# A change to a kernel

A Trainium2 kernel in Tile. Each change is traced through the code before it is run; then its result is given, and at the end why.

## The inputs

From the reference program:

~~~python
D_MODEL = 1024
BATCH = 1
SEQ = 512
DEPTH = 2
N_MEM = 256
EPS = 1e-6
NEG_INF = -1e30
HEAD_DIM = 64
ROPE_DIM = HEAD_DIM // 4
ROPE_THETA = 500000.0
A_HEADS = 8
A_WIDTH = A_HEADS * HEAD_DIM
MOBA_BLOCK = 256
MOBA_TOPK = 3
MOBA_QCHUNK = 32
B_GROUPS = 8
B_WIDTH = B_GROUPS * HEAD_DIM
GMLP_CHUNK = 128
GLA_HEADS = 4
GLA_DK = (D_MODEL // 2) // GLA_HEADS
GLA_DV = D_MODEL // GLA_HEADS
GLA_LOWRANK = 16
GLA_TAU = 16.0
GLA_CHUNK = 64
X_HEADS = 4
X_HEAD_DIM = D_MODEL // X_HEADS
D_FF = -(-8 * D_MODEL // (3 * 256)) * 256
EV_IN = 3 * A_WIDTH + 2 * B_WIDTH
OD_IN = 2 * GLA_HEADS * GLA_DK + 2 * GLA_HEADS * GLA_DV
kernel_name = 'hybrid_moba_gmlp_gla_trunk'
~~~

The reference program's inputs, by name, type and shape:

~~~text
x: float32 [1, 512, 1024]
mem: float32 [1, 256, 1024]
positions: int32 [1, 512]
norm_mix: float32 [2, 1024]
norm_mem_q: float32 [2, 1024]
norm_mem_kv: float32 [2, 1024]
norm_ffn: float32 [2, 1024]
ev_w_in: float32 [1, 1024, 2560]
ev_q_gain: float32 [1, 64]
ev_k_gain: float32 [1, 64]
ev_w_s: float32 [1, 8, 128, 128]
ev_b_s: float32 [1, 8, 128]
ev_ln_g: float32 [1, 8, 64]
ev_ln_b: float32 [1, 8, 64]
ev_w_out: float32 [1, 1024, 1024]
od_w_in: float32 [1, 1024, 3072]
od_w_g1: float32 [1, 1024, 16]
od_w_g2: float32 [1, 16, 512]
od_b_g: float32 [1, 512]
od_o_gain: float32 [1, 4, 256]
od_w_out: float32 [1, 1024, 1024]
xa_w_q: float32 [2, 1024, 1024]
xa_w_kv: float32 [2, 1024, 2048]
xa_q_gain: float32 [2, 256]
xa_k_gain: float32 [2, 256]
xa_w_out: float32 [2, 1024, 1024]
ffn_w_gu: float32 [2, 1024, 5632]
ffn_w_down: float32 [2, 2816, 1024]
~~~

## The kernel

This version passes the check below. Parts that the changes do not touch are left out, as marked.

~~~python
from collections import deque
from contextlib import ExitStack
from decimal import Decimal
import concourse.bass as bass
import concourse.tile as tile
from concourse import mybir
from concourse._compat import with_exitstack
F32 = mybir.dt.float32
F32R = mybir.dt.float32r
BF16 = mybir.dt.bfloat16
I32 = mybir.dt.int32
AF = mybir.ActivationFunctionType
ALU = mybir.AluOpType
AX = mybir.AxisListType
PSUM = bass.MemoryType.PSUM
P = 128
T = 512
NT = T // P
D = 1024
KD = D // P
MEM = 256
FF = 2816
EPS = 1e-6
INV_FREQ = [1.0, 0.1939227432012558, 0.03760603070259094, 0.007292664609849453,
            0.0014142135623842478, 0.00027424818836152554, 5.3182957344688475e-05,
            1.0313385246263351e-05]
TWO_PI_LO = 6.283185
def _inv_two_pi_pieces(n=6, bits=12):
    pi = Decimal("3.14159265358979323846264338327950288419716939937510")
    rest = int((Decimal(1) / (2 * pi)) * (Decimal(2) ** 120))
    out, pos = [], 120
    for _ in range(n):
        top = rest.bit_length()
        sh = max(top - bits, 0)
        hi = rest >> sh
        out.append(float(hi) * 2.0 ** (sh - pos))
        rest -= hi << sh
    return out
class Slots:
    def __init__(self, pool, n):
        self.pool, self.free_list = pool, deque(range(n))
        self.owner, self.count = {}, 0
    def get(self, shape=(P, T), dtype=F32):
        i = self.free_list.popleft()
        self.count += 1
        t = self.pool.tile(list(shape), dtype, tag=f"slot{i}", name=f"slot{i}_{self.count}")
        self.owner[id(t)] = (i, t)
        return t
    def free(self, *ts):
        for t in ts:
            i, _ = self.owner.pop(id(t))
            self.free_list.append(i)
@with_exitstack
def trunk(ctx: ExitStack, tc: tile.TileContext, io, out):
    nc = tc.nc
    V, A, G, PE = nc.vector, nc.scalar, nc.gpsimd, nc.tensor
    cp = ctx.enter_context(tc.tile_pool(name="const", bufs=1))
    wp = ctx.enter_context(tc.tile_pool(name="wts", bufs=3))
    tp = ctx.enter_context(tc.tile_pool(name="tmp", bufs=5))
    sp = ctx.enter_context(tc.tile_pool(name="small", bufs=8))
    pm = ctx.enter_context(tc.tile_pool(name="pmm", bufs=4, space=PSUM))
    pa = ctx.enter_context(tc.tile_pool(name="patt", bufs=2, space=PSUM))
    slp = ctx.enter_context(tc.tile_pool(name="slots", bufs=1))
    sl = Slots(slp, NSLOTS)
    def ps_mm():
        return pm.tile([P, T], F32, tag="mm", name="ps_mm")
    def ps_s():
        return pa.tile([P, T], F32, tag="s", name="ps_s")
    def ps_t():
        return pa.tile([P, T], F32, tag="t", name="ps_t")
    banks = {"m": ps_mm, "s": ps_s, "t": ps_t}
    def tmp(dtype=F32, tag="tmp", bufs=TMP):
        return tp.tile([P, T], dtype, tag=tag, name=tag, bufs=bufs)
    def small(n, dtype=F32, bufs=8):
        return sp.tile([P, n], dtype, tag=f"s{n}", name=f"s{n}", bufs=bufs)
    def split(h, l, src, scale=None):
        if scale is None:
            A.activation(h, src, AF.Copy)
            V.tensor_tensor(l, src, h.bitcast(F32), ALU.subtract)
        else:
            A.activation(h, src, AF.Copy, scale=scale)
            V.scalar_tensor_tensor(l, src, scale, h.bitcast(F32), ALU.mult, ALU.subtract)
    def split_slots(src, scale=None):
        h, l = sl.get(dtype=F32R), sl.get(dtype=F32R)
        split(h, l, src, scale)
        return h, l
    def load_w(ap, shape):
        raw = wp.tile(shape, F32, tag="raw", name="raw", bufs=NRAW)
        nc.sync.dma_start(raw, ap)
        return split_w(raw, shape)
    def split_w(raw, shape):
        h = wp.tile(shape, F32R, tag="wh", name="wh", bufs=NWH)
        l = wp.tile(shape, F32R, tag="wl", name="wl", bufs=NWL)
        split(h, l, raw)
        return h, l
    def mm3(ps, ah, al, bh, bl, start, stop):
        PE.matmul(ps, ah, bh, start=start, stop=False)
        PE.matmul(ps, ah, bl, start=False, stop=False)
        PE.matmul(ps, al, bh, start=False, stop=stop)
    def transpose(ps, src):
        PE.transpose(ps, src, ident)
    def rsqrt_cols(src, n, scale):
        m = small(n)
        V.tensor_scalar(m, src, scale, EPS, ALU.mult, ALU.add)
        r = small(n)
        G.tensor_tensor(r, m, mhalf[:, :n], ALU.pow)
        return r
    ident = cp.tile([P, P], F32, name="ident")
# ... lines 109 to 111 left out
    ones = cp.tile([P, 1], F32, name="ones")
    V.memset(ones, 1.0)
    ones_r = cp.tile([P, P], F32R, name="ones_r")
    V.tensor_scalar(ones_r, ident, 0.0, 1.0, ALU.mult, ALU.add)
    mhalf = cp.tile([P, 16], F32, name="mhalf")
    V.memset(mhalf, -0.5)
    rows_a = cp.tile([16, P], F32, name="rows_a")
    nc.scalar.dma_start(rows_a, io["norm_mix"].rearrange("l (k p) -> (l k) p", p=P))
    x_t = [[sl.get(), sl.get()] for _ in range(NT)]
    first = io["ev_w_in"][0].rearrange("(k p) c -> p k c", p=P)[:, 0:2, 2048:2048 + T]
    first_w = wp.tile([P, 2, T], F32, tag="raw", name="raw", bufs=NRAW)
# ... lines 123 to 127 left out
    rows = cp.tile([P, P], F32, name="rows")
    r0 = {}
    n = 0
    with tc.issue_after(made.ins):
# ... lines 132 to 148 left out
        pos_i = cp.tile([P, NT], I32, name="pos_i")
        nc.gpsimd.dma_start(pos_i, io["positions"].rearrange("b (t p) -> p (b t)", p=P))
        rgain = cp.tile([P, 2, 16], F32, name="rgain")
        nc.gpsimd.dma_start(rgain[:, 0, :], io["ev_q_gain"][0:1, 0:16].to_broadcast([P, 16]))
        params = nc.gpsimd.dma_start(rgain[:, 1, :], io["ev_k_gain"][0:1, 0:16].to_broadcast([P, 16]))
    pca = cp.tile([P, 16], F32, name="pca")
    ps = ps_t()
    PE.transpose(ps[:, :16], rows_a, ident[:16, :16])
    V.tensor_copy(pca, ps[:, :16])
    pc = cp.tile([P, nrow], F32, name="pc")
    def pcol(name, i):
        if name == "norm_mix":
            return pca[:, i:i + 1]
        return pc[:, r0[name] + i:r0[name] + i + 1]
# ... lines 163 to 165 left out
    ss4 = cp.tile([P, NT, 2], F32, name="ss4")
    def squares(hf):
        for t in range(NT):
            j = tmp()
            A.activation(j, x_t[t][hf], AF.Square, accum_out=ss4[:, t, hf:hf + 1])
    squares(0)
    for k in range(KD):
        ps = banks[XP[k]]()
# ... lines 174 to 184 left out
    def rb_of(rcol):
# ... lines 186 to 191 left out
        ps = ps_t()
        PE.matmul(ps, ones_r, dh, start=True, stop=False)
        PE.matmul(ps, ones_r, dl, start=False, stop=True)
        rb = tp.tile([P, T], F32, tag="rb", name="rb", bufs=1)
        A.activation(rb, ps, AF.Copy)
        return rb
    def col_sums(ps, src):
        for t in range(NT):
            PE.matmul(ps[:, t:t + 1], src[:, t * P:(t + 1) * P], ones, start=True, stop=True)
# ... lines 201 to 206 left out
    nm = Norm()
    nm.h, nm.l, nm.rcol, nm.rb = hH, hL, rcol, rb
    def prep(nm, m, gcol):
        h, l = split_slots(xT[m], gcol)
        nm.h.append(h)
        nm.l.append(l)
        sum_squares(nm, m)
    def sum_squares(nm, m):
        if m == 0:
            nm.acc = sl.get()
            A.activation(nm.acc, xT[m], AF.Square)
        else:
            sq = tmp()
            A.activation(sq, xT[m], AF.Square)
            V.tensor_tensor(nm.acc, nm.acc, sq, ALU.add)
    def prep7(nm, m, gcol):
        y = sl.get((P, 2, MEM))
        yf = y.rearrange("p a b -> p (a b)")
        A.activation(yf, xT[m], AF.Copy, scale=gcol)
        nm.y.append(y)
        if len(nm.y) == 2:
            blocks7(nm, *nm.y)
            nm.y = []
    def blocks7(nm, y0, y1):
        first = len(nm.ops) % 2 == 0
        h, l = [[sl.get((P, 2, MEM), F32R) for _ in range(3)] for _ in range(2)]
        split(h[0][:, 0, :], l[0][:, 0, :], y0[:, 0, :])
        e = sl.get((P, 2, MEM))
        V.tensor_tensor(e[:, 0, :], y0[:, 1, :], y1[:, 1, :], ALU.subtract)
        V.tensor_tensor(e[:, 1, :], e[:, 0, :], y0[:, 0, :], ALU.subtract)
        if first:
            nm.e4 = sl.get((P, 2, MEM))
        V.tensor_tensor(nm.e4[:, 0 if first else 1, :], y1[:, 0, :], e[:, 1, :], ALU.add)
        V.tensor_tensor(y0[:, 1, :], y0[:, 0, :], y0[:, 1, :], ALU.subtract)
        split(h[1], l[1], y1)
        split(h[0][:, 1, :], l[0][:, 1, :], y0[:, 1, :])
        split(h[2], l[2], e)
        sl.free(y0, y1, e)
        op = {"A11": (h[0], l[0], 0), "S3": (h[0], l[0], 1), "A12": (h[1], l[1], 0), "A22": (h[1], l[1], 1),
              "S1": (h[2], l[2], 0), "S2": (h[2], l[2], 1)}
        nm.ops.append(op)
        nm.slots += h + l
        if not first:
            h4, l4 = sl.get((P, 2, MEM), F32R), sl.get((P, 2, MEM), F32R)
            split(h4, l4, nm.e4)
            sl.free(nm.e4)
            nm.slots += [h4, l4]
            for i in range(2):
                nm.ops[-2 + i]["S4"] = (h4, l4, i)
    def finish(nm, row=True):
        ps = ps_t()
        col_sums(ps, nm.acc)
        sl.free(nm.acc)
        nm.rcol = rsqrt_cols(ps[:, :NT], NT, 1.0 / D)
        if row:
            nm.rb = rb_of(nm.rcol)
    def new_norm():
        nm = Norm()
        nm.h, nm.l = [], []
        nm.y, nm.ops, nm.slots = [], [], []
        return nm
    def free_norm(nm):
        sl.free(*nm.h)
        sl.free(*nm.l)
    def wview(w):
        return w.rearrange("(k p) c -> p k c", p=P)
    def ws_tile(wv, c0, bh, bl, k0=0):
        nk = len(bh)
        wh, wl = load_w(wv[:, k0:k0 + nk, c0:c0 + P], [P, nk, P])
        ps = ps_mm()
        for k in range(nk):
            mm3(ps, wh[:, k, :], wl[:, k, :], bh[k], bl[k], k == 0, k == nk - 1)
        return ps
    def gemm_as(load, ah, al, ntok, evac):
        nk = len(ah)
        pss = [ps_mm() for _ in range(ntok)]
        for kc in range(nk // 2):
            wh, wl = load(kc)
            for t in range(ntok):
                for kk in range(2):
                    k = kc * 2 + kk
                    st, sp_ = k == 0, k == nk - 1
                    a, b = ah[k][:, t * P:(t + 1) * P], al[k][:, t * P:(t + 1) * P]
                    PE.matmul(pss[t], a, wh[:, kk, :], start=st, stop=False)
                    PE.matmul(pss[t], b, wh[:, kk, :], start=False, stop=False)
                    PE.matmul(pss[t], a, wl[:, kk, :], start=False, stop=sp_)
                if kc == nk // 2 - 1:
                    evac(t, pss[t])
    def as_loader(wv, c0, k0=0):
        def load(kc):
            return load_w(wv[:, k0 + 2 * kc:k0 + 2 * kc + 2, c0:c0 + T], [P, 2, T])
        return load
    def mm7(wv, c0, c1, w, ops, sink, tick):
        n2 = len(ops) // 2
        def block(kh, c, p):
            return wv[:, 4 * p + kh:4 * p + kh + 3:2, c:c + w]
        def load(kh, c, p):
            raw = wp.tile([P, 2, T], F32, tag="raw", name="raw", bufs=NRAW)
            nc.sync.dma_start(raw[:, :, 0:w], block(kh, c, p))
            return raw
        def new_hl():
            return (wp.tile([P, 2, T], F32R, tag="wh", name="wh", bufs=NWH),
                    wp.tile([P, 2, T], F32R, tag="wl", name="wl", bufs=NWL))
        q = []
        for p in range(n2):
            q.append([sl.get(), sl.get()])
            for i in range(2):
                k = 4 * p + 2 * i
                nc.sync.dma_start(q[p][i][:, 0:w], wv[:, k, c1:c1 + w])
                nc.gpsimd.dma_start(q[p][i][:, 0:w], wv[:, k, c0:c0 + w], accum_op=ALU.add)
        pa_, pc_, pb_ = [[banks[g]() for _ in range(2)] for g in "mst"]
        def raw_block(kh, c):
            def get(p):
                raw = load(kh, c, p)
                h, l = new_hl()
                split(h[:, :, 0:w], l[:, :, 0:w], raw[:, :, 0:w])
                return h, l
            return get
        def chain_sum(kh=None, c=None):
            def get(p):
                h, l = new_hl()
                for i in range(2):
                    split(h[:, i, 0:w], l[:, i, 0:w], q[p][i][:, 0:w])
                    if kh is not None:
                        nc.gpsimd.dma_start(q[p][i][:, 0:w], wv[:, 4 * p + kh + 2 * i, c:c + w],
                                            accum_op=ALU.add)
                if kh is None:
                    sl.free(*q[p])
                return h, l
            return get
        b12 = []
        for p in range(n2):
            b12.append(wp.tile([P, 2, T], F32, tag="b12", name="b12", bufs=2))
            nc.sync.dma_start(b12[p][:, :, 0:w], block(0, c1, p))
            nc.gpsimd.dma_start(b12[p][:, :, 0:w], block(1, c1, p), accum_op=ALU.add)
        def t3(p):
            h, l = new_hl()
            split(h[:, :, 0:w], l[:, :, 0:w], b12[p][:, :, 0:w])
            return h, l
        def product(acc, first, get, name, end):
            for p in range(n2):
                h, l = get(p)
                tick()
                for i in range(2):
                    oh, ol, j = ops[2 * p + i][name]
                    st, sp_ = first and p == 0 and i == 0, p == n2 - 1 and i == 1
                    for t in range(2):
                        o = acc[t][:, 0:w]
                        ah, al = oh[:, j, t * P:(t + 1) * P], ol[:, j, t * P:(t + 1) * P]
                        PE.matmul(o, ah, h[:, i, 0:w], start=st, stop=False, skip_group_check=True)
                        PE.matmul(o, al, h[:, i, 0:w], start=False, stop=False, skip_group_check=True)
                        PE.matmul(o, ah, l[:, i, 0:w], start=False, stop=sp_, skip_group_check=True)
                        if sp_:
                            sink(end, t, o)
        product(pa_, True, raw_block(0, c0), "A11", "m")
        product(pb_, True, raw_block(1, c0), "A12", "b")
        product(pc_, True, chain_sum(1, c1), "S1", "q")
        product(pc_, False, raw_block(1, c1), "S4", "c")
        product(pa_, False, chain_sum(1, c0), "S2", "u")
        product(pa_, False, t3, "S3", "v")
        product(pa_, False, chain_sum(), "A22", "a")
    def mem_prep(l):
        mh, ml, rss = [], [], []
        ss = [small(2), small(2)]
        for hf in range(2):
            r = [sl.get(), sl.get()]
            for mt in range(2):
                nc.sync.dma_start(r[mt], io["mem"][0, mt * P:(mt + 1) * P, hf * T:(hf + 1) * T])
            for mt in range(2):
                j = sl.get()
                A.activation(j, r[mt], AF.Square, accum_out=ss[mt][:, hf:hf + 1])
                sl.free(j)
            for k2 in range(2):
                ps = ps_s()
                for kk in range(2):
                    k = 2 * k2 + kk
                    for mt in range(2):
                        transpose(ps[:, kk * MEM + mt * P:kk * MEM + (mt + 1) * P],
                                  r[mt][:, k * P:(k + 1) * P])
                h, l_ = sl.get((P, 2, MEM), F32R), sl.get((P, 2, MEM), F32R)
                for kk in range(2):
                    split(h[:, kk, :], l_[:, kk, :], ps[:, kk * MEM:(kk + 1) * MEM],
                          pcol("norm_mem_kv", l * KD + 4 * hf + 2 * k2 + kk))
                mh.append(h)
                ml.append(l_)
            sl.free(*r)
        for mt in range(2):
            s1 = small(1)
            V.tensor_tensor(s1, ss[mt][:, 0:1], ss[mt][:, 1:2], ALU.add)
            rs = cp.tile([P, 1], F32, name=f"rs{l}{mt}")
            V.tensor_copy(rs, rsqrt_cols(s1, 1, 1.0 / D))
            r2 = cp.tile([P, 1], F32, name=f"rs2{l}{mt}")
            V.scalar_tensor_tensor(r2, rs, 1.0 / 256, rs, ALU.mult, ALU.mult)
            rss.append((rs, r2))
        return mh, ml, rss
    def kv_proj(l, mh, ml, rss):
        wv = wview(io["xa_w_kv"][l])
        ah = [mh[k // 2][:, k % 2, :] for k in range(KD)]
        al = [ml[k // 2][:, k % 2, :] for k in range(KD)]
        kh, kl = [], []
        vh = [[None, None], [None, None]]
        vl = [[None, None], [None, None]]
        def keys(half):
            kn = [None, None]
            def evac_k(mt, ps):
# ... lines 412 to 420 left out
                for hh in range(2):
                    V.tensor_scalar(kn[mt][:, hh * MEM:(hh + 1) * MEM], ps[:, hh * MEM:(hh + 1) * MEM],
                                    r[:, hh:hh + 1], None, ALU.mult)
            gemm_as(as_loader(wv, half * T), ah, al, 2, evac_k)
            return kn
        def turn(kn):
            for hh in range(2):
                ps = banks[KV_TURN[l]]()
                for dt in range(2):
                    for mt in range(2):
                        transpose(ps[:, dt * MEM + mt * P:dt * MEM + (mt + 1) * P],
                                  kn[mt][:, hh * MEM + dt * P:hh * MEM + (dt + 1) * P])
                h, l_ = sl.get((P, 2, MEM), F32R), sl.get((P, 2, MEM), F32R)
                for dt in range(2):
                    split(h[:, dt, :], l_[:, dt, :], ps[:, dt * MEM:(dt + 1) * MEM], gkq[l][:, dt:dt + 1])
                kh.append(h)
                kl.append(l_)
            sl.free(*kn)
        def values(half):
            def evac_v(mt, ps):
                vh[mt][half], vl[mt][half] = split_slots(ps, rss[mt][0])
            gemm_as(as_loader(wv, D + half * T), ah, al, 2, evac_v)
        kn = []
        for stage in ("K0", "K1", "T0", "V0", "T1", "V1"):
# ... lines 445 to 455 left out
    def drain(g):
        for last in g:
            pass
        return last
    def out_part(w, k0, ch, cl, done=None):
        for m2 in range(KD // 2):
            out_tiles(wview(w), k0, ch, cl, m2, done)
    def out_tiles(wv, k0, ch, cl, m2, done):
        nk = len(ch)
        wh, wl = load_w(wv[:, k0:k0 + nk, m2 * 2 * P:(m2 + 1) * 2 * P], [P, nk, 2 * P])
        for mm in range(2):
            m = 2 * m2 + mm
            ms = slice(mm * P, (mm + 1) * P)
            ps = ps_mm()
            for k in range(nk):
                mm3(ps, wh[:, k, ms], wl[:, k, ms], ch[k], cl[k], k == 0, k == nk - 1)
            V.tensor_tensor(xT[m], ps, xT[m], ALU.add)
            if done is not None:
                done(m)
    def out_last(w, k0, ch, cl, nm, gname, l, seven=False):
        make = prep7 if seven else prep
        out_part(w, k0, ch, cl, lambda m: make(nm, m, pcol(gname, l * KD + m)))
        if not seven:
            finish(nm)
    wv = wview(io["ev_w_in"][0])
    conH, conL = [None] * 8, [None] * 8
    ps = ps_t()
    PE.transpose(ps[:, :nrow], rows[:nrow, :], ident[:nrow, :nrow])
    V.tensor_copy(pc, ps[:, :nrow])
    colq = cp.tile([P, 1], F32, name="colq")
# ... lines 486 to 489 left out
    for l in range(2):
        g = cp.tile([P, 2], F32, name=f"gkq{l}")
# ... lines 492 to 494 left out
    ang = cp.tile([P, 1, NT, 8], F32, name="ang")
    posf = cp.tile([P, NT], F32, name="posf")
# ... lines 497 to 500 left out
    NP_ = len(pieces)
    parts = cp.tile([P, 2, NT * 8], F32R, name="parts")
# ... lines 503 to 505 left out
    NR = 2 * NT * 8
# ... lines 507 to 511 left out
    prodr = sl.get((P, NP_, NR))
    def frac(dst, src, ti, tr):
        V.tensor_copy(ti, src)
        V.tensor_copy(tr, ti)
        V.tensor_tensor(dst, src, tr, ALU.subtract)
    frac(prod, prod, prodi, prodr)
    rev = cp.tile([P, 2, NT * 8], F32, name="rev")
    V.tensor_reduce(rev[:, 0, :], prod.rearrange("p i (a n) -> p n (i a)", a=2), AX.X, ALU.add)
    sl.free(prod, prodi, prodr)
    ri = cp.tile([P, 2 * NT * 8], I32, name="ri")
    rr = cp.tile([P, 2 * NT * 8], F32, name="rr")
# ... lines 523 to 526 left out
    sc = cp.tile([P, 2, NT, 8], F32, name="sc")
    A.activation(sc.rearrange("p a t j -> p a (t j)"), rev, AF.Sin, scale=TWO_PI_LO)
    tab = cp.tile([P, 2, NT, 4, 8], F32, name="tab")
# ... lines 530 to 537 left out
    def qk_group(g):
        view = wv[:, :, 0:1024].rearrange("p k (s c) -> p k s c", s=2)
        qn = [None] * NT
        def load(kc):
            return load_w4(view[:, 2 * kc:2 * kc + 2, :, g * 256:(g + 1) * 256])
        def load_w4(ap):
            raw = wp.tile([P, 2, T], F32, tag="raw", name="raw", bufs=NRAW)
            for kk in range(2):
                nc.sync.dma_start(raw[:, kk, :].rearrange("p (s c) -> p s c", s=2), ap[:, kk])
            return split_w(raw, [P, 2, T])
# ... lines 548 to 562 left out
                def bc(ap, n):
                    return ap.unsqueeze(1).to_broadcast([P, 4, n])
# ... lines 565 to 572 left out
    def qk_turn(qn, new_ps):
        res = []
        for b in range(4):
            ps = new_ps()
            for t in range(NT):
                transpose(ps[:, t * P:(t + 1) * P], qn[t][:, b * P:(b + 1) * P])
            res.append(split_slots(ps, colq if b < 2 else None))
        sl.free(*qn)
        return res
    def moba_pair(j, qk):
        for pr in (j % 2,):
# ... lines 584 to 586 left out
            for par in range(2):
# ... lines 588 to 617 left out
                for gi, grp in enumerate(((0,), (1, 3), (2,))):
# ... lines 619 to 627 left out
                    if gi < 3:
                        hl = wp.tile([P, 2, T], F32R, tag="b12", name="b12", bufs=2)
# ... lines 630 to 652 left out
    maskneg = cp.tile([P, P], BF16, name="maskneg")
    identb = cp.tile([P, P], BF16, name="identb")
    V.tensor_copy(identb, ident)
    mz = sp.tile([P, P], F32, tag="cm", name="mz", bufs=1)
# ... lines 657 to 662 left out
    uT, qn, qk, st = [], {}, {}, {}
    def gating_rows():
        lng, lnb = sl.get(), sl.get()
        with tc.issue_after(params.ins):
            gating_row_loads(lng, lnb)
        st["ln"] = lng, lnb
    def gating_row_loads(lng, lnb):
        nc.gpsimd.dma_start(lng, io["ev_ln_g"].rearrange("l g d -> l (g d)").to_broadcast([P, T]))
        nc.gpsimd.dma_start(lnb, io["ev_ln_b"].rearrange("l g d -> l (g d)").to_broadcast([P, T]))
# ... lines 672 to 716 left out
    def gating_u(m):
        ps = ws_tile(wv, 1536 + m * P, nm.h, nm.l)
        u = sl.get()
        V.tensor_tensor(u, ps, nm.rb, ALU.mult)
        A.activation(u, u, AF.Gelu)
        uT.append(u)
# ... lines 723 to 747 left out
    def values():
        def evac(t, ps):
            vP[t] = [sl.get(dtype=F32R), sl.get(dtype=F32R)]
            for hf in range(2):
                src = ps[:, hf * MEM:(hf + 1) * MEM].rearrange("p (r e c) -> p r e c", r=2, e=2)
                dst = vP[t][hf].rearrange("p (r b c) -> p r b c", r=2, b=4)
                for e in range(2):
                    split(dst[:, :, 3 * e, :], dst[:, :, 1 + e, :], src[:, :, e, :], nm.rcol[:, t:t + 1])
        gemm_as(as_loader(wv, 1024), nm.h, nm.l, NT, evac)
    def run(token):
        if token == "rows":
            gating_rows()
        elif token == "ws":
            gating_weights()
        elif token == "pv":
            gating_v()
        elif token[0] == "u":
            gating_u(int(token[1]))
        elif token[0] == "x":
            mix(int(token[1]))
        elif token == "v":
            values()
        elif token[0] == "q":
            qn[int(token[1])] = qk_group(int(token[1]))
        elif token[0] == "t":
            qk[int(token[1])] = qk_turn(qn[int(token[1])], banks[token[2]])
        elif token[0] == "a":
            moba_pair(int(token[1]), qk[int(token[1]) // 2])
        elif token == "free":
            free_norm(nm)
        elif token == "mem":
            st["kv"] = kv_proj(0, *mem_prep(0))
        elif token == "k":
            st["kvout"] = next(st["kv"])
        elif token == "out":
            out_part(io["ev_w_out"][0], 4, conH[4:], conL[4:])
            sl.free(*conH[4:])
            sl.free(*conL[4:])
# ... lines 786 to 790 left out
    nm = new_norm()
# ... lines 792 to 794 left out
    def cross(l, nm, kv):
        kh, kl, vh, vl = kv
        wv = wview(io["xa_w_q"][l])
        r2 = None
        oH, oL = [], []
        for hd in range(4):
            qH, qL = [], []
            acc = sl.get()
            for dt in range(2):
# ... lines 804 to 807 left out
                if dt == 0:
                    A.activation(acc, ps, AF.Square)
                else:
                    sq = tmp()
                    A.activation(sq, ps, AF.Square)
                    V.tensor_tensor(acc, acc, sq, ALU.add)
            if hd == 3:
                free_norm(nm)
            if r2 is None:
                r2 = cp.tile([P, NT], F32, tag="r2", name=f"r2_{l}")
                V.scalar_tensor_tensor(r2, nm.rcol, 1.0 / 256, nm.rcol, ALU.mult, ALU.mult)
            pst = ps_s()
            col_sums(pst, acc)
            sl.free(acc)
            a = small(NT)
            V.tensor_tensor(a, pst[:, :NT], r2, ALU.mult)
# ... lines 824 to 826 left out
            for tt in range(2):
                ps = ps_s()
                for i in range(2):
                    t = tt * 2 + i
                    o = ps[:, i * MEM:(i + 1) * MEM]
                    for dt in range(2):
                        qh_, ql_ = qH[dt][:, t * P:(t + 1) * P], qL[dt][:, t * P:(t + 1) * P]
                        mm3(o, qh_, ql_, kh[hd][:, dt, :], kl[hd][:, dt, :], dt == 0, dt == 1)
                mx = small(2)
                V.tensor_reduce(mx, ps.rearrange("p (a m) -> p a m", a=2), AX.X, ALU.max, negate=True)
                nb = small(2)
                V.tensor_tensor(nb, mx, rq[:, tt * 2:tt * 2 + 2], ALU.mult)
                pp = sl.get()
                su = small(2)
                for i in range(2):
                    t = tt * 2 + i
                    A.activation(pp[:, i * MEM:(i + 1) * MEM], ps[:, i * MEM:(i + 1) * MEM], AF.Exp,
                                 scale=rq[:, t:t + 1], bias=nb[:, i:i + 1], accum_out=su[:, i:i + 1])
                ri_ = small(2)
                V.reciprocal(ri_, su)
# ... lines 847 to 853 left out
            for kb in range(2):
# ... lines 855 to 858 left out
                h, l_ = sl.get(dtype=F32R), sl.get(dtype=F32R)
                split(h, l_, ps)
                pth.append(h)
                ptl.append(l_)
# ... lines 863 to 872 left out
            sl.free(*ptl)
        sl.free(*kh)
        sl.free(*kl)
        for mt in range(2):
            sl.free(*vh[mt])
            sl.free(*vl[mt])
        nn = new_norm()
        out_part(io["xa_w_out"][l], 0, oH[:4], oL[:4])
        out_last(io["xa_w_out"][l], 4, oH[4:], oL[4:], nn, "norm_ffn", l, True)
        sl.free(*oH)
        sl.free(*oL)
        return nn
    blocks_ff = [(0, 4), (4, 6), (6, 10), (10, 14), (14, 18), (18, 22)]
    class Ffn:
        def __init__(self, l, nm):
            self.wv, self.nm = wview(io["ffn_w_gu"][l]), nm
            self.gh, self.gl = {}, {}
            self.todo = deque([None, self.squares(0), self.squares(4)])
        def squares(self, m):
            def go():
                for i in range(m, m + 4):
                    sum_squares(self.nm, i)
                if m == 4:
                    finish(self.nm, False)
            return go
        def tick(self):
            if self.todo:
                f = self.todo.popleft()
                if f is not None:
                    f()
        def flush(self):
            while self.todo:
                self.tick()
        def up(self, b):
            nm = self.nm
            j0, j1 = blocks_ff[b]
            w = (j1 - j0) * P
            M, Q, U, G2 = {}, {}, {}, {}
            def scaled(dst, src, t, g):
                V.scalar_tensor_tensor(dst, src, nm.rcol[:, t:t + 1], g, ALU.mult, ALU.mult)
            def sink(what, t, ps):
                if what in ("m", "q", "c"):
                    x = sl.get()
                    {"m": M, "q": Q, "c": U}[what][t] = x
                    A.activation(x[:, :w], ps, AF.Copy)
                elif what == "b":
                    V.tensor_tensor(M[t][:, :w], M[t][:, :w], ps, ALU.add)
                    A.activation(M[t][:, :w], M[t][:, :w], AF.Silu, scale=nm.rcol[:, t:t + 1])
                elif what == "u":
                    V.tensor_tensor(U[t][:, :w], U[t][:, :w], ps, ALU.subtract)
                    scaled(U[t][:, :w], U[t][:, :w], t, M[t][:, :w])
                    sl.free(M[t])
                elif what == "v":
                    V.tensor_tensor(Q[t][:, :w], Q[t][:, :w], ps, ALU.subtract)
                else:
                    g = sl.get()
                    A.activation(g[:, :w], ps, AF.Silu, scale=nm.rcol[:, 2 + t:3 + t])
                    scaled(Q[t][:, :w], Q[t][:, :w], 2 + t, g[:, :w])
                    sl.free(g)
            mm7(self.wv, j0 * P, FF + j0 * P, w, nm.ops, sink, self.tick)
            hid = [U[0], U[1], Q[0], Q[1]]
            def turn(j):
                def go():
                    ps = ps_t()
                    for t in range(NT):
                        transpose(ps[:, t * P:(t + 1) * P], hid[t][:, (j - j0) * P:(j - j0 + 1) * P])
                    self.gh[j], self.gl[j] = split_slots(ps)
                    if j == j1 - 1:
                        sl.free(*hid)
                return go
            self.todo += [None] + [turn(j) for j in range(j0, j1)]
        def hidden(self, js):
            return [self.gh[j] for j in js], [self.gl[j] for j in js]
        def down(self, wd, b, done=None):
            js = range(*blocks_ff[b])
            def part(m2):
                def go():
                    gh, gl = self.hidden(js)
                    out_tiles(wd, js[0], gh, gl, m2, done)
                    if m2 == KD // 2 - 1:
                        sl.free(*gh)
                        sl.free(*gl)
                return go
            for m2 in range(KD // 2):
                self.todo += [None, part(m2)]
    def ffn_mid(l, nm, nn, gname, ln):
        wd = wview(io["ffn_w_down"][l])
        f = Ffn(l, nm)
        nb = len(blocks_ff)
        for b in range(nb):
            f.up(b)
            f.down(wd, b, (lambda m: prep(nn, m, pcol(gname, ln * KD + m))) if b == nb - 1 else None)
        sl.free(*nm.slots)
        f.flush()
        finish(nn)
    def ffn_last(l, nm):
        wd = wview(io["ffn_w_down"][l])
        f = Ffn(l, nm)
        nb = len(blocks_ff)
        xk = [[None, None] for _ in range(NT)]
        def turn_x(t, hf):
            def go():
                ps = ps_t()
                for i in range(4):
                    transpose(ps[:, i * P:(i + 1) * P], xT[hf * 4 + i][:, t * P:(t + 1) * P])
                xk[t][hf] = sl.get()
                A.activation(xk[t][hf], ps, AF.Copy)
            return go
        for b in range(nb):
            f.up(b)
            if b < nb - 2:
                f.down(wd, b)
            elif b == nb - 2:
                f.todo += [turn_x(t, hf) for t in range(NT) for hf in range(2)]
        sl.free(*nm.slots)
        f.flush()
        sl.free(*xT)
        js = range(blocks_ff[nb - 2][0], FF // P)
        gh, gl = f.hidden(js)
        for hf in range(2):
            def evac(t, ps):
                V.tensor_tensor(xk[t][hf], ps, xk[t][hf], ALU.add)
                nc.sync.dma_start(out[0, t * P:(t + 1) * P, hf * T:(hf + 1) * T], xk[t][hf])
            gemm_as(as_loader(wd, hf * T, k0=js[0]), gh, gl, NT, evac)
    nm = cross(0, nm, kv)
    nn = new_norm()
    ffn_mid(0, nm, nn, "norm_mix", 1)
    nm = nn
    wv = wview(io["od_w_in"][0])
    g1s = sl.get((P, KD, 48), F32R)
    V.memset(g1s.bitcast(F32), 0.0)
    g1r = sl.get((P, KD, 16))
    nc.scalar.dma_start(g1r, wview(io["od_w_g1"][0]))
    A.activation(g1s[:, :, 0:16], g1r, AF.Copy)
    V.tensor_tensor(g1s[:, :, 32:48], g1r, g1s[:, :, 0:16].bitcast(F32), ALU.subtract)
    w2r = sl.get()
    nc.scalar.dma_start(w2r[0:16, :], io["od_w_g2"][0])
# ... lines 1010 to 1016 left out
    V.tensor_copy(w2s[32:48, :], w2h[0:16, :].bitcast(F32))
    V.tensor_tensor(w2s[64:80, :], w2r[0:16, :], w2h[0:16, :].bitcast(F32), ALU.subtract)
    sl.free(w2r)
    cm = sp.tile([P, 2, 64], F32, tag="cm", name="cm", bufs=1)
# ... lines 1021 to 1024 left out
    cmi = cp.tile([P, P], I32, name="cmi")
# ... lines 1026 to 1030 left out
    def gate_low():
        ps = ps_mm()
        for k in range(KD):
            if k > 0:
                PE.matmul(ps[0:16, :], g1s[:, k, 0:16], nm.l[k], start=False, stop=False)
            PE.matmul(ps[0:48, :], g1s[:, k, 0:48], nm.h[k], start=k == 0, stop=k == KD - 1)
            if k == 0:
                PE.matmul(ps[0:16, :], g1s[:, k, 0:16], nm.l[k], start=False, stop=False)
        sl.free(g1r, g1s)
        zl = tmp()
        A.activation(zl[0:16, :], ps[32:48, :], AF.Copy)
        z1 = tmp()
        V.tensor_tensor(z1[0:16, :], ps[0:16, :], zl[0:16, :], ALU.add)
        V.tensor_tensor(z1[0:16, :], z1[0:16, :], nm.rb[0:16, :], ALU.mult)
        zh = tmp(F32R)
        A.activation(zh[0:16, :], z1[0:16, :], AF.Copy)
        V.tensor_copy(zst[0:16, :], zh[0:16, :].bitcast(F32))
        V.tensor_tensor(zst[32:48, :], z1[0:16, :], zh[0:16, :].bitcast(F32), ALU.subtract)
        V.tensor_copy(zst[64:80, :], zh[0:16, :].bitcast(F32))
    def gate_decays():
# ... lines 1051 to 1055 left out
        for hd in range(4):
            ps = ps_t()
            PE.matmul(ps, w2s[:, hd * P:(hd + 1) * P], zst, start=True, stop=True)
            zb, e = sl.get(), sl.get()
            V.tensor_scalar(zb, ps, pcol("od_b_g", hd), None, ALU.add)
            V.scalar_tensor_tensor(e, zb, -1.0, zb, ALU.mult, ALU.max)
            zbs.append(zb)
# ... lines 1063 to 1104 left out
        ps = ps_t()
# ... lines 1106 to 1110 left out
    def gla_v(pr):
        def evac(t, ps):
            gv[pr][t], gvl[pr][t] = split_slots(ps, nm.rcol[:, t:t + 1])
        gemm_as(as_loader(wv, 1024 + pr * T), nm.h, nm.l, NT, evac)
    def gla_r(hd):
        rT = []
        for dv in range(2):
            ps = ws_tile(wv, 2048 + (2 * hd + dv) * P, nm.h, nm.l)
            r = sl.get()
            V.tensor_tensor(r, ps, nm.rb, ALU.mult)
            A.activation(r, r, AF.Silu)
            rT.append(r)
        hs["r", hd] = rT
    def gla_core(hd):
# ... lines 1125 to 1130 left out
        ps = ps_t()
# ... lines 1132 to 1134 left out
            def qv(q_):
                return q_[i][:, t % 2, :].rearrange("p (b j) -> p b j", b=3)[:, 0:3:2, :]
# ... lines 1137 to 1142 left out
        st, sH, sL = None, None, None
        pso = None
        for c in range(8):
# ... lines 1146 to 1153 left out
            if c > 0:
                ql = slice(par * 64, par * 64 + P)
                mm3(o, qpH[t // 2][:, t % 2, ql], qpL[t // 2][:, t % 2, ql], sH, sL, False, par == 1)
            if c < 7:
                psd = ps_s()
                ks = slice(t * P, (t + 1) * P)
                mm3(psd[:, :MEM], ksH[rs, ks], ksL[rs, ks], vh_[t][rs, vs], vl_[t][rs, vs], True, True)
                sn = tp.tile([P, MEM], F32, tag="st", name="st", bufs=2)
                if c == 0:
                    V.tensor_copy(sn, psd[:, :MEM])
                else:
                    V.scalar_tensor_tensor(sn, st, ep[:, c * 64 + 63:c * 64 + 64], psd[:, :MEM],
                                           ALU.mult, ALU.add)
                st = sn
                sH = tp.tile([P, MEM], F32R, tag="sH", name="sH", bufs=2)
                sL = tp.tile([P, MEM], F32R, tag="sL", name="sL", bufs=2)
                split(sH, sL, sn)
            if par == 1 and t % 2 == 1:
                ss = small(2)
                for i in range(2):
# ... lines 1174 to 1186 left out
        for dv in range(2):
            ps = ps_t()
            for t in range(NT):
                c0 = (t % 2) * MEM + dv * P
                transpose(ps[:, t * P:(t + 1) * P], osb[t // 2][:, c0:c0 + P])
            V.scalar_tensor_tensor(rT[dv], ps, pcol("od_o_gain", 2 * hd + dv), rT[dv], ALU.mult, ALU.mult)
            h, l_ = split_slots(rT[dv])
            oH.append(h)
# ... lines 1195 to 1200 left out
    def run_gla(token):
        if token == "z":
            gate_low()
        elif token == "g":
            gate_decays()
        elif token[0] == "Q":
            gla_qk(int(token[1]))
        elif token[0] == "V":
            gla_v(int(token[1]))
        elif token[0] == "R":
            gla_r(int(token[1]))
        elif token[0] == "S":
            gla_core(int(token[1]))
        elif token == "free":
            free_norm(nm)
        elif token == "out":
            out_part(io["od_w_out"][0], 0, oH[:4], oL[:4])
        elif token == "mem":
            hs["kv"] = kv_proj(1, *mem_prep(1))
        elif token == "k":
            hs["kvout"] = next(hs["kv"])
    for token in GLA_ORDER.split():
        run_gla(token)
    kv = hs["kvout"]
    nn = new_norm()
    out_last(io["od_w_out"][0], 4, oH[4:], oL[4:], nn, "norm_mem_q", 1)
    sl.free(*oH)
    sl.free(*oL)
    nm = nn
    nm = cross(1, nm, kv)
    ffn_last(1, nm)
NSLOTS = 72
TMP = 3
NRAW = 2
NWL = 3
NWH = 3
XP = "mmmmstst"
KV_TURN = "ms"
ORDER = ("rows ws pv u0 u1 u2 u3 mem q0 x0 x1 x2 x3 t0t v a0 q1 a1 free k k t1m a2 a3 "
         "k k k k out")
GLA_ORDER = "z g Q0 R0 V0 S0 Q1 R1 S1 Q2 V1 R2 S2 Q3 R3 free S3 out mem k k k k k k"
_INS = ["x", "mem", "positions", "norm_mix", "norm_mem_q", "norm_mem_kv", "norm_ffn",
        "ev_w_in", "ev_q_gain", "ev_k_gain", "ev_w_s", "ev_b_s", "ev_ln_g", "ev_ln_b", "ev_w_out",
        "od_w_in", "od_w_g1", "od_w_g2", "od_b_g", "od_o_gain", "od_w_out",
        "xa_w_q", "xa_w_kv", "xa_q_gain", "xa_k_gain", "xa_w_out", "ffn_w_gu", "ffn_w_down"]
def kernel(**inputs):
    import numpy as np
    import concourse.bacc as bacc
    from concourse.bass_utils import run_bass_kernel_spmd
    nc = bacc.Bacc("TRN2", target_bir_lowering=False, num_devices=1)
    arrays, io = {}, {}
    for name in _INS:
        a = np.ascontiguousarray(inputs[name])
        arrays[f"in_{name}"] = a
        io[name] = nc.dram_tensor(f"in_{name}", a.shape, mybir.dt.from_np(a.dtype), kind="ExternalInput").ap()
    out = nc.dram_tensor("out_dram", (1, T, D), F32, kind="ExternalOutput").ap()
    with tile.TileContext(nc, schedule_with_timeline_sim=True) as tc:
        trunk(tc, io, out)
    r = run_bass_kernel_spmd(nc, [arrays], core_ids=[0])
    return r.results[0]["out_dram"]
~~~

## The check

Each version is built for the chip and then run in the instruction-level simulator with its race detector on. The run must end, and the outputs must be finite and agree with the reference within bounds. A version can fail by a data race, a semaphore race, a deadlock, NaN or inf, wrong values, a read of memory that it has not written, or a refusal by the build. The simulator fills memory that was never written with NaN and refuses most reads of bytes that still belong to an earlier tile. Tile gives a tile its slot at its first write; tiles of one tag take their slots in the order in which the code first writes them, while other ready work may be reordered; a deadlock over slots is found when the kernel is built.

## Change 1, to the kernel above

~~~diff
--- before.py
+++ after.py
@@ -296,75 +296,106 @@
         def load(kc):
             return load_w(wv[:, k0 + 2 * kc:k0 + 2 * kc + 2, c0:c0 + T], [P, 2, T])
         return load
-    def mm7(wv, c0, c1, w, ops, sink, tick):
-        n2 = len(ops) // 2
-        def block(kh, c, p):
-            return wv[:, 4 * p + kh:4 * p + kh + 3:2, c:c + w]
-        def load(kh, c, p):
-            raw = wp.tile([P, 2, T], F32, tag="raw", name="raw", bufs=NRAW)
-            nc.sync.dma_start(raw[:, :, 0:w], block(kh, c, p))
-            return raw
-        def new_hl():
-            return (wp.tile([P, 2, T], F32R, tag="wh", name="wh", bufs=NWH),
-                    wp.tile([P, 2, T], F32R, tag="wl", name="wl", bufs=NWL))
-        q = []
-        for p in range(n2):
-            q.append([sl.get(), sl.get()])
-            for i in range(2):
-                k = 4 * p + 2 * i
-                nc.sync.dma_start(q[p][i][:, 0:w], wv[:, k, c1:c1 + w])
-                nc.gpsimd.dma_start(q[p][i][:, 0:w], wv[:, k, c0:c0 + w], accum_op=ALU.add)
-        pa_, pc_, pb_ = [[banks[g]() for _ in range(2)] for g in "mst"]
-        def raw_block(kh, c):
-            def get(p):
-                raw = load(kh, c, p)
-                h, l = new_hl()
-                split(h[:, :, 0:w], l[:, :, 0:w], raw[:, :, 0:w])
+    def pinned(dst, src):
+        tc.keep_in_program_order(nc.sync.dma_start(dst, src))
+    class Step:
+        def __init__(self, load, get, mm):
+            self.load, self.get, self.mm = load, get, mm
+    class Mm7:
+        def __init__(self, wv, c0, c1, w, ops, sink):
+            self.wv, self.c0, self.c1, self.w, self.ops, self.sink = wv, c0, c1, w, ops, sink
+            self.n2 = 2
+            self.q, self.b12, self.banks = [], [], {}
+        def block(self, kh, c, p):
+            return self.wv[:, 4 * p + kh:4 * p + kh + 3:2, c:c + self.w]
+        def load_sum(self, i):
+            q, w = sl.get(), self.w
+            self.q.append(q)
+            pinned(q[:, 0:w], self.wv[:, 2 * i, self.c1:self.c1 + w])
+            nc.gpsimd.dma_start(q[:, 0:w], self.wv[:, 2 * i, self.c0:self.c0 + w], accum_op=ALU.add)
+        def load_b12(self, p):
+            t, w = wp.tile([P, 2, T], F32, tag="b12", name="b12", bufs=2), self.w
+            self.b12.append(t)
+            pinned(t[:, :, 0:w], self.block(0, self.c1, p))
+            nc.gpsimd.dma_start(t[:, :, 0:w], self.block(1, self.c1, p), accum_op=ALU.add)
+        def steps(self, nxt):
+            w, n2 = self.w, self.n2
+            def bank(g):
+                if g not in self.banks:
+                    self.banks[g] = [banks[g]() for _ in range(2)]
+                return self.banks[g]
+            def split_new(src):
+                h = wp.tile([P, 2, T], F32R, tag="wh", name="wh", bufs=NWH)
+                l = wp.tile([P, 2, T], F32R, tag="wl", name="wl", bufs=NWL)
+                if isinstance(src, list):
+                    for i in range(2):
+                        split(h[:, i, 0:w], l[:, i, 0:w], src[i][:, 0:w])
+                else:
+                    split(h[:, :, 0:w], l[:, :, 0:w], src[:, :, 0:w])
                 return h, l
-            return get
-        def chain_sum(kh=None, c=None):
-            def get(p):
-                h, l = new_hl()
-                for i in range(2):
-                    split(h[:, i, 0:w], l[:, i, 0:w], q[p][i][:, 0:w])
-                    if kh is not None:
-                        nc.gpsimd.dma_start(q[p][i][:, 0:w], wv[:, 4 * p + kh + 2 * i, c:c + w],
-                                            accum_op=ALU.add)
-                if kh is None:
-                    sl.free(*q[p])
-                return h, l
-            return get
-        b12 = []
-        for p in range(n2):
-            b12.append(wp.tile([P, 2, T], F32, tag="b12", name="b12", bufs=2))
-            nc.sync.dma_start(b12[p][:, :, 0:w], block(0, c1, p))
-            nc.gpsimd.dma_start(b12[p][:, :, 0:w], block(1, c1, p), accum_op=ALU.add)
-        def t3(p):
-            h, l = new_hl()
-            split(h[:, :, 0:w], l[:, :, 0:w], b12[p][:, :, 0:w])
-            return h, l
-        def product(acc, first, get, name, end):
+            def raw_block(kh, c):
+                raws = {}
+                def load(p):
+                    raws[p] = wp.tile([P, 2, T], F32, tag="raw", name="raw", bufs=NRAW)
+                    pinned(raws[p][:, :, 0:w], self.block(kh, c, p))
+                return load, lambda p: split_new(raws.pop(p))
+            def chain_sum(kh=None, c=None):
+                def get(p):
+                    q = self.q[2 * p:2 * p + 2]
+                    hl = split_new(q)
+                    if kh is None:
+                        sl.free(*q)
+                    else:
+                        for i in range(2):
+                            nc.gpsimd.dma_start(q[i][:, 0:w], self.wv[:, 4 * p + kh + 2 * i, c:c + w],
+                                                accum_op=ALU.add)
+                    return hl
+                return None, get
+            def product(g, first, weights, name, end):
+                load, get = weights
+                def mm(p, hl):
+                    h, l = hl
+                    acc = bank(g)
+                    for i in range(2):
+                        oh, ol, j = self.ops[2 * p + i][name]
+                        st, sp_ = first and p == 0 and i == 0, p == n2 - 1 and i == 1
+                        for t in range(2):
+                            o = acc[t][:, 0:w]
+                            ah, al = oh[:, j, t * P:(t + 1) * P], ol[:, j, t * P:(t + 1) * P]
+                            PE.matmul(o, ah, h[:, i, 0:w], start=st, stop=False, skip_group_check=True)
+                            PE.matmul(o, al, h[:, i, 0:w], start=False, stop=False, skip_group_check=True)
+                            PE.matmul(o, ah, l[:, i, 0:w], start=False, stop=sp_, skip_group_check=True)
+                            if sp_:
+                                self.sink(end, t, o)
+                return [Step(None if load is None else (lambda p=p: load(p)), lambda p=p: get(p),
+                             lambda hl, p=p: mm(p, hl)) for p in range(n2)]
+            c0, c1 = self.c0, self.c1
+            res = (product("m", True, raw_block(0, c0), "A11", "m")
+                   + product("s", True, chain_sum(1, c1), "S1", "q")
+                   + product("t", True, raw_block(1, c0), "A12", "b")
+                   + product("m", False, chain_sum(1, c0), "S2", "u")
+                   + product("s", False, raw_block(1, c1), "S4", "c")
+                   + product("m", False, (None, lambda p: split_new(self.b12[p])), "S3", "v")
+                   + product("m", False, chain_sum(), "A22", "a"))
+            def also(i, f):
+                before = res[i].load
+                res[i].load = lambda: (before() if before else None, f())
             for p in range(n2):
-                h, l = get(p)
-                tick()
-                for i in range(2):
-                    oh, ol, j = ops[2 * p + i][name]
-                    st, sp_ = first and p == 0 and i == 0, p == n2 - 1 and i == 1
-                    for t in range(2):
-                        o = acc[t][:, 0:w]
-                        ah, al = oh[:, j, t * P:(t + 1) * P], ol[:, j, t * P:(t + 1) * P]
-                        PE.matmul(o, ah, h[:, i, 0:w], start=st, stop=False, skip_group_check=True)
-                        PE.matmul(o, al, h[:, i, 0:w], start=False, stop=False, skip_group_check=True)
-                        PE.matmul(o, ah, l[:, i, 0:w], start=False, stop=sp_, skip_group_check=True)
-                        if sp_:
-                            sink(end, t, o)
-        product(pa_, True, raw_block(0, c0), "A11", "m")
-        product(pb_, True, raw_block(1, c0), "A12", "b")
-        product(pc_, True, chain_sum(1, c1), "S1", "q")
-        product(pc_, False, raw_block(1, c1), "S4", "c")
-        product(pa_, False, chain_sum(1, c0), "S2", "u")
-        product(pa_, False, t3, "S3", "v")
-        product(pa_, False, chain_sum(), "A22", "a")
+                also(6 + p, lambda p=p: self.load_b12(p))
+            if nxt is not None:
+                for i in range(4):
+                    also(10 + i, lambda i=i: nxt.load_sum(i))
+            return res
+    def run_steps(steps, tick):
+        hl, n = {}, len(steps)
+        for s in range(-LEAD, n):
+            if 0 <= s + LEAD < n and steps[s + LEAD].load is not None:
+                steps[s + LEAD].load()
+            if 0 <= s + AHEAD < n:
+                hl[s + AHEAD] = steps[s + AHEAD].get()
+            if s >= 0:
+                steps[s].mm(hl.pop(s))
+                tick(s)
     def mem_prep(l):
         mh, ml, rss = [], [], []
         ss = [small(2), small(2)]
@@ -886,7 +917,7 @@
     class Ffn:
         def __init__(self, l, nm):
             self.wv, self.nm = wview(io["ffn_w_gu"][l]), nm
-            self.gh, self.gl = {}, {}
+            self.gh, self.gl, self.turns = {}, {}, {}
             self.todo = deque([None, self.squares(0), self.squares(4)])
         def squares(self, m):
             def go():
@@ -903,6 +934,20 @@
         def flush(self):
             while self.todo:
                 self.tick()
+        def run(self, ended):
+            mms = [self.up(b) for b in range(len(blocks_ff))]
+            for i in range(4):
+                mms[0].load_sum(i)
+            steps = []
+            for i, m in enumerate(mms):
+                steps += m.steps(mms[i + 1] if i + 1 < len(mms) else None)
+            def tick(s):
+                if s % 14 == 13:
+                    b = s // 14
+                    self.todo += [None] + self.turns[b]
+                    ended(b)
+                self.tick()
+            run_steps(steps, tick)
         def up(self, b):
             nm = self.nm
             j0, j1 = blocks_ff[b]
@@ -911,15 +956,15 @@
             def scaled(dst, src, t, g):
                 V.scalar_tensor_tensor(dst, src, nm.rcol[:, t:t + 1], g, ALU.mult, ALU.mult)
             def sink(what, t, ps):
-                if what in ("m", "q", "c"):
+                if what in ("m", "q", "u"):
                     x = sl.get()
-                    {"m": M, "q": Q, "c": U}[what][t] = x
+                    {"m": M, "q": Q, "u": U}[what][t] = x
                     A.activation(x[:, :w], ps, AF.Copy)
                 elif what == "b":
                     V.tensor_tensor(M[t][:, :w], M[t][:, :w], ps, ALU.add)
                     A.activation(M[t][:, :w], M[t][:, :w], AF.Silu, scale=nm.rcol[:, t:t + 1])
-                elif what == "u":
-                    V.tensor_tensor(U[t][:, :w], U[t][:, :w], ps, ALU.subtract)
+                elif what == "c":
+                    V.tensor_tensor(U[t][:, :w], ps, U[t][:, :w], ALU.subtract)
                     scaled(U[t][:, :w], U[t][:, :w], t, M[t][:, :w])
                     sl.free(M[t])
                 elif what == "v":
@@ -929,10 +974,9 @@
                     A.activation(g[:, :w], ps, AF.Silu, scale=nm.rcol[:, 2 + t:3 + t])
                     scaled(Q[t][:, :w], Q[t][:, :w], 2 + t, g[:, :w])
                     sl.free(g)
-            mm7(self.wv, j0 * P, FF + j0 * P, w, nm.ops, sink, self.tick)
-            hid = [U[0], U[1], Q[0], Q[1]]
             def turn(j):
                 def go():
+                    hid = [U[0], U[1], Q[0], Q[1]]
                     ps = ps_t()
                     for t in range(NT):
                         transpose(ps[:, t * P:(t + 1) * P], hid[t][:, (j - j0) * P:(j - j0 + 1) * P])
@@ -940,7 +984,8 @@
                     if j == j1 - 1:
                         sl.free(*hid)
                 return go
-            self.todo += [None] + [turn(j) for j in range(j0, j1)]
+            self.turns[b] = [turn(j) for j in range(j0, j1)]
+            return Mm7(self.wv, j0 * P, FF + j0 * P, w, nm.ops, sink)
         def hidden(self, js):
             return [self.gh[j] for j in js], [self.gl[j] for j in js]
         def down(self, wd, b, done=None):
@@ -959,9 +1004,8 @@
         wd = wview(io["ffn_w_down"][l])
         f = Ffn(l, nm)
         nb = len(blocks_ff)
-        for b in range(nb):
-            f.up(b)
-            f.down(wd, b, (lambda m: prep(nn, m, pcol(gname, ln * KD + m))) if b == nb - 1 else None)
+        f.run(lambda b: f.down(wd, b, (lambda m: prep(nn, m, pcol(gname, ln * KD + m)))
+                               if b == nb - 1 else None))
         sl.free(*nm.slots)
         f.flush()
         finish(nn)
@@ -978,12 +1022,12 @@
                 xk[t][hf] = sl.get()
                 A.activation(xk[t][hf], ps, AF.Copy)
             return go
-        for b in range(nb):
-            f.up(b)
+        def ended(b):
             if b < nb - 2:
                 f.down(wd, b)
             elif b == nb - 2:
                 f.todo += [turn_x(t, hf) for t in range(NT) for hf in range(2)]
+        f.run(ended)
         sl.free(*nm.slots)
         f.flush()
         sl.free(*xT)
@@ -1230,6 +1274,8 @@
     nm = cross(1, nm, kv)
     ffn_last(1, nm)
 NSLOTS = 72
+LEAD = 5
+AHEAD = 2
 TMP = 3
 NRAW = 2
 NWL = 3
~~~

### Trace

1. Hunks in order.
   - `mm7` becomes `pinned`, `Step`, `Mm7` and `run_steps`. Touched: tags "raw" (2 buffers), "wh" and "wl" (3 each), "b12" (2), the slot tiles, and banks m, s and t.
   - Product order becomes A11, S1, A12, S2, S4, S3, A22, two steps each: 14 steps a block.
   - `Ffn.__init__` gains `turns`. `run` chains all six blocks in one step list, with `tick(s)` after each step's matmuls.
   - `sink`: "u" now creates U by a copy; "c" computes `ps - U`.
   - `turn` builds `hid` late; `up` returns an `Mm7`.
   - `ffn_mid` and `ffn_last` pass callbacks.
   - Constants: LEAD = 5, AHEAD = 2.

2. Algebra. Before: U = (S1+S4) from bank s, then minus (A11+S2) from bank m. Now "u" at step 7 copies A11+S2, and "c" at step 9 gives `ps - U`, the same difference. M gets A12 and Silu at step 5, before "c" reads it. Q comes from S1 at step 3, and "v" at step 11 subtracts A11+S2+S3. The q tiles are read by S1, then grow by (kh 1, c1), are read by S2, grow by (kh 1, c0), and are read by A22: the old chain. The values agree.

3. Accumulation bits. Does start=True clear a live sum? Each group owns two whole banks. First matmul: `first and p == 0 and i == 0`, once per bank on m at A11, s at S1, t at A12. The Trainium skill's PSUM page says the clear covers only that bank and the written quadrants; no other group is in these banks. Closed.

4. `nm.rcol` must exist at step 5. Todo starts as [None, squares(0), squares(4)]: ticks 0, 1, 2, so `finish` runs after step 2. Closed by order.

5. Bank t. Bank t is taken at step 4 and kept to step 5. Turns of a four-wide block run at ticks 0 to 3 of the next block, and tick 4 pops None. Closed. Bank m: the block holds two of four, and `out_tiles` takes one at a time from the other two.

6. Slot tiles. `ops` has 4 entries, so `n2 = 2` matches. During a block: xT 8, nm slots 4·6 + 2·2 = 28, q 4 plus next q 4, M, U and Q up to 6, hidden halves 8, hid 4: 62, below 72. In `ffn_last` the last block has xk 8 in place of next q 4 and comes to about 62 with block 4's halves. No empty `popleft` appears.

7. b12: loaded at local s = 1, 2 (steps 6, 7 minus 5), split at s = 8, 9 (steps 10, 11 minus 2). The next pair is written at s = 1, 2 of the next block. Two buffers suffice.

8. Raw tiles of the pipeline alone. Steps that load raw: 0, 1, 4, 5, 8, 9. Loads are traced at local s = -5, -4, -1, 0, 3, 4; their splits at s = -2, -1, 2, 3, 6, 7. At s = 3 raw 8 needs raw 4's buffer, split at s = 2. At s = 4 raw 9 needs raw 5's, split at s = 3. Never more than two are held, and the older splits are traced before the newer writes. Closed for this stream alone.

9. What about the other user of the tag? `out_tiles` calls `load_w`: `raw = wp.tile(shape, F32, tag="raw", name="raw", bufs=NRAW)`, then `wh` and `wl` in `split_w`. It runs inside `tick`. When? At global s = 13: `self.todo += [None] + self.turns[0]`, then `down` adds None, part for four m2; the tick pops the first None. Block 1 ticks: local 0 to 3 are turns 0 to 3, 4 is None, 5 is part(0), 6 is None, 7 is part(1), 9 is part(2), 11 is part(3).

10. State at local s = 5 (global 19). Traced so far: load(8) at s = 3, load(9) at s = 4, get(7) at s = 5, mm(5). Splits of raw 8 and raw 9 are in get(8) at s = 6 and get(9) at s = 7. So both raw buffers belong to raw 8 and raw 9 when part(0) asks for a third, Rp.

11. Can Rp wait until raw 8 is released? The release needs the split of get(8), which writes a new "wh" tile H8. Code order of first writes in tag "wh" is H7, Hp, H8, since part(0)'s `split_w` is traced before get(8). Tiles of one tag are first written in that order, so H8 cannot be written before Hp. Hp is written by `A.activation(h, src, AF.Copy)` with src = Rp. Hence:
    - Rp's DMA waits for raw 8's buffer;
    - raw 8's buffer waits for the split into H8;
    - H8 waits for the first write of Hp;
    - Hp waits for Rp.

    This is a cycle.

12. Could some other choice break it? Reordering of ready work does not help, since none of the four is ready. Could Rp come before raw 8 or raw 9? Tag order places them first, and their DMAs are pinned by `keep_in_program_order`. A spare "wh" buffer does not matter, as the block is the order and not the count. NRAW stays 2 in the constants. In the old code each raw was loaded and split in one `get` call before `tick()`, so no raw was unsplit when `out_tiles` ran; the cycle is new.

13. Local s = 11 repeats it: the following block's raw 0 and 1 are loaded at s = 9 and 10 and split at 12 and 13, with part(3) at 11. Parts at 7 and 9 find a free buffer.

14. Remaining places. "wh" with three buffers: at a tick H(s+1) and H(s+2) are held and H(s) is released by mm(s), leaving one for a part. Closed. `pinned` is HWDGE with no cast; the accumulating DMA is issued from gpsimd, which the Trainium skill's DMA page requires for accumulate. Its write and the pinned write to the same bytes are a dependency Tile orders. Left-out lines of `cross` do not bear on the cycle.

15. Forecast: the arithmetic and other buffers hold, but the first `out_tiles` in the second FFN block wants a third raw buffer ahead of the splits that would free one, on every schedule. A deadlock over slots found at build is expected.

Verdict before the run: it deadlocks (chance of passing: 8 in 100).

### Result

The version deadlocked.

~~~text
DeadlockException: Deadlock detected!
Tile slot40_455_7149 (needed by I-7153, InstMemset from kernel.py::1137) is waiting for a slot of tag 'slot40' of pool 'slots' (bufs=1); all of that tag's slots are held by slot40_281_3974.
Tile slot58_458_7152 (needed by I-7158, InstMemset from kernel.py::1137) is waiting for a slot of tag 'slot58' of pool 'slots' (bufs=1); all of that tag's slots are held by slot58_284_3977.
Tile slot57_456_7150 (needed by I-7157, InstMemset from kernel.py::1137) is waiting for a slot of tag 'slot57' of pool 'slots' (bufs=1); all of that tag's slots are held by slot57_282_3975.
Tile slot41_457_7151 (needed by I-7154, InstMemset from kernel.py::1137) is waiting for a slot of tag 'slot41' of pool 'slots' (bufs=1); all of that tag's slots are held by slot41_283_3976.
Tile raw_4602 (needed by I-4603, InstDMACopy from kernel.py::89) is waiting for a slot of tag 'raw' (without tag= or offset=, a tile's tag is its name) of pool 'wts' (bufs=2); all of that tag's slots are held by raw_4520, raw_4551.
If the tiles on a line above must be live at the same time, raise bufs= for their tag or give some of them another tag.
  line 1303, in kernel: with tile.TileContext(nc, schedule_with_timeline_sim=True) as tc:
~~~

## Trying a fix

Steps 9 to 11 found this cycle. `raw_4602` is `part(0)`'s tile; holders `raw_4520` and `raw_4551` are raw 8 and raw 9. The `slot40`, `slot41`, `slot57` and `slot58` lines are likely consequences. Queued parts must wait while both raw buffers hold unsplit loads.

~~~diff
--- before.py
+++ after.py
@@ -299,4 +299,5 @@
     def pinned(dst, src):
         tc.keep_in_program_order(nc.sync.dma_start(dst, src))
+    held = []
     class Step:
         def __init__(self, load, get, mm):
@@ -337,7 +338,11 @@
                 raws = {}
                 def load(p):
+                    held.append(p)
                     raws[p] = wp.tile([P, 2, T], F32, tag="raw", name="raw", bufs=NRAW)
                     pinned(raws[p][:, :, 0:w], self.block(kh, c, p))
-                return load, lambda p: split_new(raws.pop(p))
+                def get(p):
+                    held.pop()
+                    return split_new(raws.pop(p))
+                return load, get
             def chain_sum(kh=None, c=None):
                 def get(p):
@@ -919,4 +924,5 @@
             self.wv, self.nm = wview(io["ffn_w_gu"][l]), nm
             self.gh, self.gl, self.turns = {}, {}, {}
+            self.parts = set()
             self.todo = deque([None, self.squares(0), self.squares(4)])
         def squares(self, m):
@@ -947,5 +953,7 @@
                     self.todo += [None] + self.turns[b]
                     ended(b)
-                self.tick()
+                f = self.todo[0] if self.todo else None
+                if len(held) < NRAW or f not in self.parts:
+                    self.tick()
             run_steps(steps, tick)
         def up(self, b):
@@ -1000,5 +1008,7 @@
                 return go
             for m2 in range(KD // 2):
-                self.todo += [None, part(m2)]
+                f = part(m2)
+                self.parts.add(f)
+                self.todo.append(f)
     def ffn_mid(l, nm, nn, gname, ln):
         wd = wview(io["ffn_w_down"][l])
~~~

Two raws are unsplit at local ticks 0, 1, 4, 5, 10 and 11. Without the spacers, parts run at 6 to 9 after a four-wide block, and at 2, 3, 6, 7 after a two-wide one; each finds a buffer whose release is traced earlier. No space is added and slots return no later. The risk is adjacent parts sharing three `wh` buffers, or a hidden fault in values or races. Chance of passing: 85 in 100.

The patched version passed the check.

The pass confirms the raw cycle and leaves no slot deadlock behind; that the slot lines were only consequences rested in part on left-out lines. The patch cures the fault for the check and was not run on a chip. It gives up the empty ticks between parts and delays some parts. Dropping the spacers was not tested alone. In the last block no next raws exist, so "10 and 11" do not hold there.

## Why change 1 failed

Tiles of one tag are first written in code order, which is a rule of the check. A raw tile's buffer therefore cannot come back through a split whose "wh" tile is written, in that order, after the "wh" tile of the request that waits for it.

The kernel before the change loaded and split each raw in one `get` before `tick()`, so two buffers sufficed.

On a chip. The build stops while the instructions are being ordered, so no program exists and nothing reaches a chip.

The trace in hindsight. The forecast was right, and steps 8 to 11 decided it. Step 5 is false in one place. In `ffn_last`, `ended(4)` adds the `turn_x` entries with no None before them, so tick 4 of the last block runs `turn_x(0, 0)`, which asks for a bank of tag "t" while step 4's two are held. It does no harm, since step 5's matmuls and the "b" sink that release them do not wait for `turn_x`, and the patched version passed with that order unchanged. The recount gives the same figures: 28 slots for the norm, loads at s = -5, -4, -1, 0, 3, 4, and parts at local 5, 7, 9, 11 after a four-wide block. The patched version kept 72 slots, which bears out step 6's claim that they suffice, though not its count of about 62. Step 13's second site was never reached on its own; in the patched version the parts are done by local 9, so none is queued at local 11. The cycle itself rested on no left-out line.

To carry over. When loads are moved ahead of their splits in a software pipeline, count the unsplit tiles of each tag at every point where a callback allocates from the same tag. Then see whether the split that would free one must come after the callback's own first write in another shared tag.
